# A change to a kernel

A Trainium2 kernel in Tile. Each change is traced through the code before it is run; then its result is given, and at the end why.

## The reference

~~~python
import numpy as np
def setup_inputs():
    batch, n_heads, seq_t, seq_s, channels = 8, 12, 512, 512, 64
    return {
        "x": np.random.randn(batch, n_heads, seq_t, channels).astype(np.float32),
        "y": np.random.randn(batch, n_heads, seq_s, channels).astype(np.float32),
    }
def reference(x: np.ndarray, y: np.ndarray) -> np.ndarray:
    return np.einsum('bhtc,bhsc->bhts', x, y).astype(np.float32)
import numpy as _np_drawn
_drawn = setup_inputs
def setup_inputs():
    _np_drawn.random.seed(105514959)
    return _drawn()
~~~

## The kernel

This version passes the check below.

~~~python
from contextlib import ExitStack
import concourse.bass as bass
import concourse.tile as tile
from concourse import bass_utils, mybir
from concourse._compat import with_exitstack
from concourse.masks import make_identity
@with_exitstack
def kernel_body(
    ctx: ExitStack,
    tc: tile.TileContext,
    x: bass.AP,
    y: bass.AP,
    out: bass.AP,
):
    nc = tc.nc
    B, H, T, C = x.shape
    _, _, S, _ = y.shape
    P = 128
    G = 4
    Q = P // G
    R = T // Q
    NG = B * H // G
    K = R // 2
    fp32 = mybir.dt.float32
    bf16 = mybir.dt.bfloat16
    assert C * 2 == P and S == T and R == 16
    xv = x.rearrange("b h t c -> (b h t c)").rearrange("(g p n) -> g p n", p=P, n=R * C)
    yv = y.rearrange("b h t c -> (b h t c)").rearrange("(g p n) -> g p n", p=P, n=R * C)
    ov = out.rearrange("b h t s -> (b h t s)").rearrange("(g p n) -> g p n", p=P, n=R * S)
    const = ctx.enter_context(tc.tile_pool(name="const", bufs=1))
    lpool = ctx.enter_context(tc.tile_pool(name="lpool", bufs=6))
    bpool = ctx.enter_context(tc.tile_pool(name="bpool", bufs=2))
    tpool = ctx.enter_context(tc.tile_pool(name="tpool", bufs=2))
    opool = ctx.enter_context(tc.tile_pool(name="opool", bufs=4))
    ptpool = ctx.enter_context(tc.tile_pool(name="ptpsum", bufs=2, space=bass.MemoryType.PSUM))
    pmpool = ctx.enter_context(tc.tile_pool(name="pmpsum", bufs=3, space=bass.MemoryType.PSUM))
    loaded = {}
    def load(g):
        xs = lpool.tile([P, R * C], fp32)
        ys = lpool.tile([P, R * C], fp32)
        nc.sync.dma_start(ys, yv[g])
        nc.sync.dma_start(xs, xv[g])
        loaded[g] = (xs, ys)
    for g in range(6):
        load(g)
    ident = const.tile([P, P], bf16)
    make_identity(nc, ident)
    def prepare(g, made):
        xs, ys = loaded.pop(g)
        yb = bpool.tile([P, R, 2, C], bf16)
        nc.gpsimd.tensor_copy(
            yb, ys.rearrange("p (r c) -> p r c", c=C).unsqueeze(2).to_broadcast([P, R, 2, C])
        )
        xb = bpool.tile([P, R * C], bf16)
        nc.gpsimd.tensor_copy(xb, xs)
        if g + 6 < NG:
            load(g + 6)
        yield
        yT = tpool.tile([P, G * Q, R], bf16)
        xT = tpool.tile([P, K, P], bf16)
        for half in range(2):
            pt = ptpool.tile([P, K, P], bf16)
            for k in range(K):
                nc.tensor.transpose(
                    pt[:, k, :], yb[:, half * K + k].rearrange("p a c -> p (a c)"), ident
                )
            dst = yT[:, :, half * K:(half + 1) * K].rearrange("p n k -> p k n")
            if half == 0:
                nc.vector.tensor_copy(dst, pt)
            else:
                nc.scalar.activation(dst, pt, mybir.ActivationFunctionType.Copy)
            yield
        pt = ptpool.tile([P, K, P], bf16)
        for k in range(K):
            nc.tensor.transpose(pt[:, k, :], xb[:, k * P:(k + 1) * P], ident)
        nc.vector.tensor_copy(xT, pt)
        made[g] = (xT, yT.rearrange("p n k -> p (n k)"))
        yield
    made = {}
    for _ in prepare(0, made):
        pass
    for g in range(NG):
        xT, yT = made.pop(g)
        steps = prepare(g + 1, made) if g + 1 < NG else iter(())
        ot = opool.tile([P, R, S], fp32)
        edge = g == 0 or g == NG - 1
        for k in range(K):
            if k % 2 == 0:
                next(steps, None)
            pm = pmpool.tile([P, 2, S], fp32)
            for h in range(G):
                for par in range(2):
                    nc.tensor.matmul(
                        pm[h * Q:(h + 1) * Q, par, :],
                        xT[par * C:(par + 1) * C, k, h * Q:(h + 1) * Q],
                        yT[par * C:(par + 1) * C, h * S:(h + 1) * S],
                        start=True, stop=True,
                    )
            if k % 2 == 0:
                nc.scalar.activation(ot[:, 2 * k:2 * k + 2, :], pm, mybir.ActivationFunctionType.Copy)
            else:
                nc.vector.tensor_copy(ot[:, 2 * k:2 * k + 2, :], pm)
            if edge and k % 2 == 1:
                a, b = (2 * k - 2) * S, (2 * k + 2) * S
                nc.sync.dma_start(ov[g][:, a:b], ot.rearrange("p r s -> p (r s)")[:, a:b])
        if not edge:
            nc.sync.dma_start(ov[g], ot.rearrange("p r s -> p (r s)"))
_INS = ['x', 'y']
_OUTS = [((8, 12, 512, 512), 'float32')]
def kernel(**inputs):
    import numpy as _np
    import concourse.bacc as _bacc
    import concourse.tile as _tile
    from concourse import mybir as _mybir
    from concourse.bass_utils import run_bass_kernel_spmd as _run
    nc = _bacc.Bacc("TRN2", target_bir_lowering=False, num_devices=1)
    arrays, args = {}, []
    for name in _INS:
        a = _np.ascontiguousarray(inputs[name])
        if a.dtype.kind in "iu":
            a = a.astype(_np.int64)
        arrays[f"in_{name}_dram"] = a
        args.append(nc.dram_tensor(f"in_{name}_dram", a.shape, _mybir.dt.from_np(a.dtype), kind="ExternalInput").ap())
    for i, (shape, dtype) in enumerate(_OUTS):
        dt = _mybir.dt.from_np(_np.dtype(dtype))
        args.append(nc.dram_tensor(f"out_{i}_dram", shape, dt, kind="ExternalOutput").ap())
    with _tile.TileContext(nc) as tc:
        kernel_body(tc, *args)
    r = _run(nc, [arrays], core_ids=[0])
    got = tuple(r.results[0][f"out_{i}_dram"] for i in range(len(_OUTS)))
    return got[0]
~~~

## The check

Each version is built for the chip and then run in the instruction-level simulator with its race detector on. The run must end, and the outputs must be finite and agree with the reference within bounds. A version can fail by a data race, a semaphore race, a deadlock, NaN or inf, wrong values, a read of memory that it has not written, or a refusal by the build. The simulator fills memory that was never written with NaN and refuses most reads of bytes that still belong to an earlier tile. Tile gives a tile its slot at its first write; tiles of one tag take their slots in the order in which the code first writes them, while other ready work may be reordered; a deadlock over slots is found when the kernel is built.

## Change 1, to the kernel above

~~~diff
--- before.py
+++ after.py
@@ -3,7 +3,6 @@
 import concourse.tile as tile
 from concourse import bass_utils, mybir
 from concourse._compat import with_exitstack
-from concourse.masks import make_identity
 @with_exitstack
 def kernel_body(
     ctx: ExitStack,
@@ -21,90 +20,177 @@
     R = T // Q
     NG = B * H // G
     K = R // 2
+    BODY = 6
+    NL = 6
+    NO = 4
+    NT = 2
     fp32 = mybir.dt.float32
     bf16 = mybir.dt.bfloat16
-    assert C * 2 == P and S == T and R == 16
+    COPY = mybir.ActivationFunctionType.Copy
+    assert C * 2 == P and S == T and R == 16 and NG % BODY == 0
     xv = x.rearrange("b h t c -> (b h t c)").rearrange("(g p n) -> g p n", p=P, n=R * C)
     yv = y.rearrange("b h t c -> (b h t c)").rearrange("(g p n) -> g p n", p=P, n=R * C)
     ov = out.rearrange("b h t s -> (b h t s)").rearrange("(g p n) -> g p n", p=P, n=R * S)
-    const = ctx.enter_context(tc.tile_pool(name="const", bufs=1))
-    lpool = ctx.enter_context(tc.tile_pool(name="lpool", bufs=6))
-    bpool = ctx.enter_context(tc.tile_pool(name="bpool", bufs=2))
-    tpool = ctx.enter_context(tc.tile_pool(name="tpool", bufs=2))
-    opool = ctx.enter_context(tc.tile_pool(name="opool", bufs=4))
-    ptpool = ctx.enter_context(tc.tile_pool(name="ptpsum", bufs=2, space=bass.MemoryType.PSUM))
-    pmpool = ctx.enter_context(tc.tile_pool(name="pmpsum", bufs=3, space=bass.MemoryType.PSUM))
-    loaded = {}
-    def load(g):
-        xs = lpool.tile([P, R * C], fp32)
-        ys = lpool.tile([P, R * C], fp32)
-        nc.sync.dma_start(ys, yv[g])
-        nc.sync.dma_start(xs, xv[g])
-        loaded[g] = (xs, ys)
-    for g in range(6):
-        load(g)
-    ident = const.tile([P, P], bf16)
-    make_identity(nc, ident)
-    def prepare(g, made):
-        xs, ys = loaded.pop(g)
-        yb = bpool.tile([P, R, 2, C], bf16)
-        nc.gpsimd.tensor_copy(
-            yb, ys.rearrange("p (r c) -> p r c", c=C).unsqueeze(2).to_broadcast([P, R, 2, C])
-        )
-        xb = bpool.tile([P, R * C], bf16)
-        nc.gpsimd.tensor_copy(xb, xs)
-        if g + 6 < NG:
-            load(g + 6)
-        yield
-        yT = tpool.tile([P, G * Q, R], bf16)
-        xT = tpool.tile([P, K, P], bf16)
-        for half in range(2):
-            pt = ptpool.tile([P, K, P], bf16)
+    sb = ctx.enter_context(tc.tile_pool(name="sb", bufs=1))
+    ps = ctx.enter_context(tc.tile_pool(name="ps", bufs=1, space=bass.MemoryType.PSUM))
+    ident = sb.tile([P, P], bf16)
+    xs = sb.tile([P, NL, R * C], fp32)
+    ys = sb.tile([P, NL, R * C], fp32)
+    xb = sb.tile([P, NT, R * C], bf16)
+    yb = sb.tile([P, NT, R, 2, C], bf16)
+    xT = sb.tile([P, NT, K, P], bf16)
+    yT = sb.tile([P, NT, G * Q, R], bf16)
+    ot = sb.tile([P, NO, R, S], fp32)
+    pt = ps.tile([P, 2, K, P], bf16)
+    pm = ps.tile([P, 3, 2, S], fp32)
+    sem = {}
+    def S_(name):
+        if name not in sem:
+            sem[name] = tc.alloc_semaphore(name)
+        return sem[name]
+    def store_cuts(g):
+        n = 4 if g in (0, NG - 1) else 1
+        return [(i * R // n, (i + 1) * R // n) for i in range(n)]
+    landed = [0] * NG
+    for g in range(NG):
+        landed[g] = 16 * sum(len(store_cuts(i)) for i in range(g % NO, g + 1, NO))
+    with tc.tile_critical():
+        for name in ("ident", "yb0", "yb1", "xb0", "xb1", "T", "y0", "y1", "x", "ma", "mv", "oa", "ov"):
+            S_(name)
+        for i in range(NL):
+            S_(f"ldx{i}"), S_(f"ldy{i}")
+        for i in range(NO):
+            S_(f"st{i}")
+        for i in range(2):
+            S_(f"pt{i}")
+        for i in range(3):
+            S_(f"pm{i}")
+        def load(g):
+            i = g % NL
+            if g >= NL:
+                nc.sync.wait_ge(S_("y1"), g - NL + 1)
+                nc.sync.wait_ge(S_("x"), g - NL + 1)
+            nc.sync.dma_start(ys[:, i], yv[g]).then_inc(S_(f"ldy{i}"), 16)
+            nc.sync.dma_start(xs[:, i], xv[g]).then_inc(S_(f"ldx{i}"), 16)
+        for g in range(NL):
+            load(g)
+        done = 0
+        for g in range(NG):
+            o = ot[:, g % NO].rearrange("p r s -> p (r s)")
+            for a, b in store_cuts(g):
+                done += 1
+                nc.sync.wait_ge(S_("oa"), done)
+                nc.sync.wait_ge(S_("ov"), done)
+                nc.sync.dma_start(ov[g][:, a * S:b * S], o[:, a * S:b * S]).then_inc(S_(f"st{g % NO}"), 16)
+            if g + NL < NG:
+                load(g + NL)
+        for g in range(NG - NO, NG):
+            nc.sync.wait_ge(S_(f"st{g % NO}"), landed[g])
+        nc.gpsimd.memset(ident, 0.0).then_inc(S_("ident"), 1)
+        nc.gpsimd.wait_ge(S_("ident"), 1)
+        nc.gpsimd.affine_select(
+            out=ident, in_=ident, compare_op=mybir.AluOpType.not_equal, fill=1.0, base=0,
+            pattern=[[-1, P]], channel_multiplier=1,
+        ).then_inc(S_("ident"), 1)
+        for g in range(NG):
+            i, t = g % NL, g % NT
+            nc.gpsimd.wait_ge(S_(f"ldy{i}"), 16 * (g // NL + 1))
+            if g >= NT:
+                nc.gpsimd.wait_ge(S_("y1"), g - NT + 1)
+            nc.gpsimd.tensor_copy(
+                yb[:, t], ys[:, i].rearrange("p (r c) -> p r c", c=C).unsqueeze(2).to_broadcast([P, R, 2, C])
+            ).then_inc(S_(f"yb{t}"), 1)
+            nc.gpsimd.wait_ge(S_(f"ldx{i}"), 16 * (g // NL + 1))
+            if g >= NT:
+                nc.gpsimd.wait_ge(S_("x"), g - NT + 1)
+            nc.gpsimd.tensor_copy(xb[:, t], xs[:, i]).then_inc(S_(f"xb{t}"), 1)
+        nc.gpsimd.wait_ge(S_("y1"), NG - NT + 1)
+        nc.gpsimd.sem_inc(S_(f"yb{NG % NT}"), 1)
+        nc.gpsimd.wait_ge(S_("x"), NG - NT + 1)
+        nc.gpsimd.sem_inc(S_(f"xb{NG % NT}"), 1)
+        pe = nc.tensor
+        def take(name, n=1):
+            pe.wait_ge(S_(name), n)
+            pe.sem_inc(S_(name), -n)
+        def transposes(src, bank, signal):
+            take(f"pt{bank}")
             for k in range(K):
-                nc.tensor.transpose(
-                    pt[:, k, :], yb[:, half * K + k].rearrange("p a c -> p (a c)"), ident
+                ins = pe.transpose(pt[:, bank, k], src(k), ident)
+            ins.then_inc(S_(signal), 1)
+        def prepare(i):
+            t = i % NT
+            take(f"yb{t}")
+            for half in range(2):
+                transposes(
+                    lambda k: yb[:, t, half * K + k].rearrange("p a c -> p (a c)"),
+                    (3 * i + half) % 2, f"y{half}",
                 )
-            dst = yT[:, :, half * K:(half + 1) * K].rearrange("p n k -> p k n")
-            if half == 0:
-                nc.vector.tensor_copy(dst, pt)
+                yield
+            take(f"xb{t}")
+            transposes(lambda k: xb[:, t, k * P:(k + 1) * P], (3 * i + 2) % 2, "x")
+            yield
+        pe.wait_ge(S_("ident"), 2)
+        for i in range(2):
+            pe.sem_inc(S_(f"pt{i}"), 1)
+        for i in range(3):
+            pe.sem_inc(S_(f"pm{i}"), 1)
+        for _ in prepare(0):
+            pass
+        with pe.Fori(0, NG // BODY):
+            for i in range(BODY):
+                t = i % NT
+                steps = prepare(i + 1)
+                take("T", 3)
+                for k in range(K):
+                    if k in (1, 3, 5):
+                        next(steps)
+                    m = (i * K + k) % 3
+                    take(f"pm{m}")
+                    for h in range(G):
+                        for par in range(2):
+                            ins = pe.matmul(
+                                pm[h * Q:(h + 1) * Q, m, par, :],
+                                xT[par * C:(par + 1) * C, t, k, h * Q:(h + 1) * Q],
+                                yT[par * C:(par + 1) * C, t, h * Q:(h + 1) * Q].rearrange("c n k -> c (n k)"),
+                                start=True, stop=True,
+                            )
+                    ins.then_inc(S_("ma" if k % 2 == 0 else "mv"), 1)
+        def copy(eng, dst, src):
+            if eng is nc.scalar:
+                return eng.activation(dst, src, COPY)
+            return eng.tensor_copy(dst, src)
+        def evacuate(eng, g, j):
+            t, bank = g % NT, (3 * g + j) % 2
+            eng.wait_ge(S_(("y0", "y1", "x")[j]), g + 1)
+            if j < 2:
+                dst, src = yT[:, t, :, j * K:(j + 1) * K], pt[:, bank].rearrange("p k n -> p n k")
             else:
-                nc.scalar.activation(dst, pt, mybir.ActivationFunctionType.Copy)
-            yield
-        pt = ptpool.tile([P, K, P], bf16)
-        for k in range(K):
-            nc.tensor.transpose(pt[:, k, :], xb[:, k * P:(k + 1) * P], ident)
-        nc.vector.tensor_copy(xT, pt)
-        made[g] = (xT, yT.rearrange("p n k -> p (n k)"))
-        yield
-    made = {}
-    for _ in prepare(0, made):
-        pass
-    for g in range(NG):
-        xT, yT = made.pop(g)
-        steps = prepare(g + 1, made) if g + 1 < NG else iter(())
-        ot = opool.tile([P, R, S], fp32)
-        edge = g == 0 or g == NG - 1
-        for k in range(K):
-            if k % 2 == 0:
-                next(steps, None)
-            pm = pmpool.tile([P, 2, S], fp32)
-            for h in range(G):
-                for par in range(2):
-                    nc.tensor.matmul(
-                        pm[h * Q:(h + 1) * Q, par, :],
-                        xT[par * C:(par + 1) * C, k, h * Q:(h + 1) * Q],
-                        yT[par * C:(par + 1) * C, h * S:(h + 1) * S],
-                        start=True, stop=True,
-                    )
-            if k % 2 == 0:
-                nc.scalar.activation(ot[:, 2 * k:2 * k + 2, :], pm, mybir.ActivationFunctionType.Copy)
-            else:
-                nc.vector.tensor_copy(ot[:, 2 * k:2 * k + 2, :], pm)
-            if edge and k % 2 == 1:
-                a, b = (2 * k - 2) * S, (2 * k + 2) * S
-                nc.sync.dma_start(ov[g][:, a:b], ot.rearrange("p r s -> p (r s)")[:, a:b])
-        if not edge:
-            nc.sync.dma_start(ov[g], ot.rearrange("p r s -> p (r s)"))
+                dst, src = xT[:, t], pt[:, bank]
+            copy(eng, dst, src).then_inc(S_(f"pt{bank}"), 1)
+        for eng, mine, first, ready, stored in (
+            (nc.vector, (0, 2), 1, "mv", "ov"),
+            (nc.scalar, (1,), 0, "ma", "oa"),
+        ):
+            def prep(g, js):
+                if g < NG:
+                    for j in js:
+                        evacuate(eng, g, j)
+                        eng.drain().then_inc(S_("T"), 1)
+            prep(0, mine)
+            for g in range(NG):
+                o = g % NO
+                if g >= NO:
+                    eng.wait_ge(S_(f"st{o}"), landed[g - NO])
+                after = {2 * (j + (first == 0)): j for j in mine}
+                cuts = [b for _, b in store_cuts(g)]
+                for k in range(first, K, 2):
+                    m = (g * K + k) % 3
+                    eng.wait_ge(S_(ready), g * (K // 2) + k // 2 + 1)
+                    copy(eng, ot[:, o, 2 * k:2 * k + 2], pm[:, m]).then_inc(S_(f"pm{m}"), 1)
+                    if 2 * k + 2 in cuts or 2 * k + 4 in cuts:
+                        eng.drain().then_inc(S_(stored), 1)
+                    if k // 2 < 3 and k // 2 in mine:
+                        prep(g + 1, (k // 2,))
 _INS = ['x', 'y']
 _OUTS = [((8, 12, 512, 512), 'float32')]
 def kernel(**inputs):
~~~

### Trace

1. Hunks in the diff's order.
- `make_identity` goes. Constants `BODY`, `NL`, `NO`, `NT` and an assertion are added.
- The pools become one SBUF pool and one PSUM pool with whole-kernel tiles: `xs`, `ys` (6 slots), `xb`, `yb`, `xT`, `yT` (2), `ot` (4), `pt` (2 banks), `pm` (3 pairs of banks).
- Semaphores, `store_cuts` and `landed` are added, and all work moves into `tile_critical`.
- SP: loads, stores and final waits. Pool: identity, two copies per group, two trailing `sem_inc` calls.
- PE: `take`, `transposes`, `prepare`, `Fori` over 4 trips of 6 groups.
- DVE and ACT: `evacuate`, copies of `pm` to `ot`, drains on `T`, `oa`, `ov`.

2. Space. NG = 96/4 = 24, K = 8, R = 16. SBUF bytes per partition: ident 256, xs and ys 49152, xb 4096, yb 8192, xT 4096, yT 8192, ot 131072, in all 205056 of about 212992. PSUM: pt is 2·8·128·2 = 4096 and pm is 3·2·512·4 = 12288, so 16384, the full eight banks. Each `pm[..., m, par, :]` is exactly one bank, and each `pt` bank is 2048 bytes. It fits.

3. Identity. The memset raises `ident` to 1, Pool waits for 1, and affine_select raises it to 2. PE waits for 2. Every byte is written before the first transpose.

4. Could Pool overwrite `yb` or `xb` early, or SP overwrite `ys` or `xs`? At g=2, slot 0, Pool waits `y1` ≥ 1, which PE's last half-1 transpose of group 0 raises; half 0 precedes it in PE order. `xb` waits `x` ≥ 1. At g=23 the threshold is 22. SP's `load(6)` waits for both at 1, and those transposes had needed the Pool copies. The load semaphores are per slot, with one DMA each in flight. Closed.

5. Could `take("T", 3)` mix groups? DVE drains twice per group (y0, x) and ACT once (y1). The transposes of group g+1 are issued only after the take in group g, so exactly three arrivals can be outstanding. The drain carries the increment, which the Trainium skill's page on PSUM accepts as a completion signal. For overwrites of `xT`/`yT` slot t, the evacuation of g+1 waits for a transpose issued after all matmuls of g-1, and the TensorE page states that matmuls complete in program order. Closed.

6. `pm`. Set m = (8g+k)%3; 48 is a multiple of 3, so the loop's `i*K + k` agrees with the consumer's `g*K + k`. Each set starts at 1, is taken before its matmuls and is returned by its copy. At g=0, k=3 takes pm0, returned by ACT's k=0 copy. `ma` and `mv` thresholds are 1 to 4 in group 0 and 93 to 96 in group 23, matching four increments each per group.

7. Stores. For g=0 the cuts are 4, 8, 12, 16: ACT drains at k=0, 2, 4, 6 and DVE at k=1, 3, 5, 7, hence four each. For a middle group, ACT drains at k=6 (2k+4=16) and DVE at k=7 (2k+2=16), one each. `landed[0]`=64 and `landed[4]`=80; the writers of slot 0 wait for these full counts, so no partial DMA count is used. Closed.

8. `pt` in a middle trip. Bank = (3g+j)%2. For g even: y0 bank 0, y1 bank 1, x bank 0. For g odd: 1, 0, 1. Preparing group 1 inside group 0: at k=1 PE takes pt1, returned by ACT after y1 of group 0. At k=3 it takes pt0, returned by DVE after x of group 0. At k=5 it takes pt1 again, returned by DVE's `prep(1, (0,))` after its k=1 copy. The next pass works because group g+1 is really evacuated.

9. The last trip. Loop trip 3, i=5 is g=23, and `steps = prepare(i + 1)` is unconditional, so group 24 is transposed too. The indices are those of i=6: t=0, banks 18%2=0, 19%2=1, 20%2=0. Is every take fed?
- `take("yb0")` and `take("xb0")`: Pool's trailing lines wait for `y1` ≥ 23 and `x` ≥ 23, met by group 22, then increment yb0 and xb0. Fed.
- k=1, `take("pt0")`: the last return to pt0 is ACT's y1 of group 23 (bank (69+1)%2=0). Fed, leaving 0.
- k=3, `take("pt1")`: returned by DVE after x of group 23 (bank 71%2=1). Fed, leaving 0.
- k=5, `take("pt0")` for x of group 24: this needs the y0 evacuation of group 24.

10. Does anything evacuate group 24? `prep` is guarded by `if g < NG`; DVE's call with g+1 = 24 does nothing and ACT's likewise. No other line increments pt0; Pool's trailing increments name only yb and xb. Count for pt0: one initial increment, plus 12 even groups × 2 and 12 odd groups × 1 = 36, giving 37. Takes over groups 0 to 24: 13×2 + 12×1 = 38. The last is one short. For pt1: 1 + 12 + 24 = 37 increments against 13 + 24 = 37 takes, balanced.

11. Consequence. `next(steps)` at k=5 runs before `take(f"pm{m}")` and that k's matmuls. PE stops at pt0 ≥ 1 with `mv` at 94. DVE at g=23, k=5 waits `mv` ≥ 95. ACT's k=6 waits `ma` ≥ 96, with only 95 reached from k=4. SP waits for the third cut's `ov`. None of these increments pt0, so there is no way out. It does not depend on timing.

12. Weighing. The buffer reuses, bank pairs and store counts close, and no earlier certain fault appears. Acceptance of `Fori` and of negative `sem_inc` is not settled by the printed lines. The pt0 shortage in the final group is certain on every schedule, so the forecast is a hang near the end of the run, after 23 complete groups.

Verdict before the run: it deadlocks (chance of passing: 4 in 100).

### Result

The version deadlocked.

~~~text
DeadlockException: Deadlock detected!
simulate(): machine quiescent with 7 timeline(s) still parked — deadlock:
  The program has branches, so an instruction said to be still to come may never run.
  Core 0: PE is stuck at I-1102 (EventSemaphore, just before kernel.py:118): pt0 (Sem129) is 0 and must be >= 1. Everything found on this core that adds to it has run; DVE I-1495 (TensorCopy, kernel.py:161) is the last in program order.
  Core 0: ACT is stuck at I-1841 (Activation, kernel.py:160): ma (Sem109) is 95 and must be >= 96. PE I-456 (Matmult, kernel.py:151) adds 1 on each pass of its loop, and PE is stuck in that loop at I-1102; 23 more instructions would add to it.
  Core 0: PL is stuck at I-1847 (Drain): SP_49 (Sem135) is 0 and must be >= 1. SP I-72 (EventSemaphore) would add 1, but comes 7 instructions after I-243, where SP is stuck.
  Core 0: SP is stuck at I-243 (DMACopy, kernel.py:84): ov (Sem112) is 28 and must be >= 29. DVE I-1525 (Drain, just before kernel.py:161) would add 1, but comes 1 instruction after I-1524, where DVE is stuck; 1 more instruction would add to it.
  Core 0: DVE is stuck at I-1524 (TensorCopy, kernel.py:161): mv (Sem110) is 94 and must be >= 95. PE I-478 (Matmult, kernel.py:151) adds 1 on each pass of its loop, and PE is stuck in that loop at I-1102; 23 more instructions would add to it.
~~~

## Trying a fix

Steps 9 to 11 found it. PE is stuck at I-1102 with pt0 at 0, needing 1: the x transposes of group 24. ACT at ma 95 of 96, DVE at mv 94 of 95 and SP at ov 28 of 29 follow. Group 24 needs its evacuations, which `if g < NG` drops.

~~~diff
--- before.py
+++ after.py
@@ -173,5 +173,5 @@
         ):
             def prep(g, js):
-                if g < NG:
+                if g <= NG:
                     for j in js:
                         evacuate(eng, g, j)
~~~

Group 24 now returns its y0 bank, so pt0 gets 39 increments against 38 takes, and the last trip runs like the others. Its data is group 22's, written and valid, and lands in slot 0 of xT and yT, whose readers in group 22 have finished. Three more increments of T stay untaken; they follow the last take. The risk left is a race or a loop semantics fault that the hang hid. Chance of passing: 87 in 100.

The patched version passed the check.

The run confirms that evacuating group 24 ends the hang and that no race lay behind it in the simulator; the patched version was not run on a chip. The patch cures the fault. It keeps the rolled loop at the price of three evacuations and three drains whose results nobody reads. PE could instead skip group 24 by peeling the last trip of the loop and leaving the preparation out of its last group, and Pool's two trailing increments would then go too.

## Why change 1 failed

A taken semaphore needs at least as many increments, its initial credit included, as its takes consume; the rule comes from the code, where `take` waits and then subtracts. Before the change `if g + 1 < NG else iter(())` stopped preparation at the last group, and each PSUM tile came from a pool that Tile tracked. The shortage holds on every schedule, so a chip would hang too (not run). The Trainium skill's page on debugging hangs lists unsatisfiable semaphore waits as a cause.

The trace in hindsight. The forecast of the trace was right. Steps 9 and 10 decided it, by following the surplus group through its takes and counting them. Step 11's account of the parked engines agrees with the message. The result settles the doubt in step 12 about `Fori` and negative `sem_inc`: both built and ran in the simulator up to the last group. The patched version, which changes only the guard of `prep`, supports the closures of the buffer reuses and counts in steps 4 to 7 in the simulator alone.

To carry over. When a rolled hardware loop replaces a Python loop and prefetches one item ahead without a guard, count every take of the surplus item against the increments that producers and consumers still issue, per semaphore and including the initial credit. Where a bank's semaphore holds a single credit and the item takes it twice, an increment must come in between.
